# A change to a kernel

A Trainium2 kernel in raw Bass. Each change is traced through the code before it is run; then its result is given, and at the end why.

## The inputs

From the reference program:

~~~python
D_MODEL = 1024
BATCH = 1
SEQ = 128
DEPTH = 2
DEC_BATCH = 1
DEC_SEQ = 256
PAST_LEN = 128
GRID_W = 64
N_EVEN = (DEPTH + 1) // 2
N_ODD = DEPTH // 2
EPS = 1e-6
GN_EPS = 64e-5
ROPE_BASE = 10000.0
Q_BLOCK = 128
H_A = 4
DK_A = 64
DV_A = 128
ALPHA_RANK = 16
GATE_NORM = 16.0
CHUNK = 64
H_B = 8
N_B = 64
W_LORA = 64
A_LORA = 64
G_LORA = 128
H_C = 8
Q_RANK = 256
KV_RANK = 128
NOPE_C = 64
ROPE_C = 32
DV_C = 64
H_D = 4
DH_D = 64
DV_D = 128
N_EXPERTS = 16
N_GROUPS = 4
EXPERTS_PER_GROUP = N_EXPERTS // N_GROUPS
TOP_K = 2
D_FF_EXPERT = 512
MIX_WIDTH = H_A * DV_A + H_B * N_B
EVEN_SPLITS = (H_A * DK_A, H_A * DK_A, H_A * DV_A, H_A * DV_A, 2 * ALPHA_RANK,
               H_B * N_B, H_B * N_B, H_B * N_B, 2 * W_LORA, 2 * A_LORA, G_LORA)
ODD_SPLITS = (Q_RANK, KV_RANK, ROPE_C, H_D * 2 * DH_D, H_D * 2 * DH_D, H_D * DV_D)
EVEN_COLS = sum(EVEN_SPLITS)
ODD_COLS = sum(ODD_SPLITS)
kernel_name = 'hybrid_diffusion_prefix_trunk_step'
~~~

The reference program's inputs, by name, type and shape:

~~~text
x_prompt: float32 [1, 128, 1024]
x_sample: float32 [1, 256, 1024]
state_gla: float32 [1, 1, 2, 4, 64, 128]
state_rwkv: float32 [1, 1, 2, 8, 64, 64]
cache_mla_ckv: float32 [1, 1, 128, 128]
cache_mla_krope: float32 [1, 1, 128, 32]
cache_diff_k: float32 [1, 1, 4, 2, 128, 64]
cache_diff_v: float32 [1, 1, 4, 128, 128]
c: float32 [1, 1024]
c_ctx: float32 [1024]
norm_g: float32 [2, 2, 1024]
w_mod: float32 [2, 1024, 6144]
b_mod: float32 [2, 6144]
ev_w_in: float32 [1, 1024, 3488]
gla_a_up: float32 [1, 2, 16, 256]
gla_a_b: float32 [1, 2, 256]
gla_o_g: float32 [1, 128]
rw_w0: float32 [1, 2, 512]
rw_w2: float32 [1, 2, 64, 512]
rw_a0: float32 [1, 2, 512]
rw_a2: float32 [1, 2, 64, 512]
rw_g2: float32 [1, 128, 512]
rw_kk: float32 [1, 512]
rw_ka: float32 [1, 512]
rw_rk: float32 [1, 8, 64]
rw_gn_g: float32 [1, 512]
rw_gn_b: float32 [1, 512]
ev_w_out: float32 [1, 1024, 1024]
od_w_in: float32 [1, 1024, 1952]
mla_qa_g: float32 [1, 256]
mla_q_up: float32 [1, 256, 768]
mla_kva_g: float32 [1, 128]
mla_kv_up: float32 [1, 128, 1024]
mla_qn_g: float32 [1, 96]
mla_kn_g: float32 [1, 96]
diff_qn_g: float32 [1, 64]
diff_kn_g: float32 [1, 64]
diff_lam: float32 [1, 4, 64]
diff_subln_g: float32 [1, 128]
od_w_out: float32 [1, 1024, 1024]
moe_w_router: float32 [1024, 16]
moe_b_router: float32 [16]
moe_w_gate: float32 [2, 16, 1024, 512]
moe_w_up: float32 [2, 16, 1024, 512]
moe_w_down: float32 [2, 16, 512, 1024]
~~~

## The kernel

This version passes the check below. Parts that the changes do not touch are left out, as marked.

~~~python
import math
from contextlib import ExitStack
import concourse.bass as bass
from concourse import mybir
F32 = mybir.dt.float32
I32 = mybir.dt.int32
ALU = mybir.AluOpType
ACT = mybir.ActivationFunctionType
AX = mybir.AxisListType
P = 128
D = 1024
KD = D // P
# ... lines 13 to 21 left out
CHUNK = KD * 512
EWL, EAA, EGL, EAL, EKB, ER, EQ, EK_, EVB, EV, EG, EVEN = 0, 128, 256, 384, 416, 928, 1440, 1696, 1952, 2464, 2976, 3488
# ... lines 24 to 69 left out
def bc(ap, axis, n):
    a = ap.unsqueeze(axis)
    shape = list(a.shape)
    shape[axis] = n
    return a.broadcast_to(shape)
def build(nc, io, known):
    seen = {}
    count = {"pe": 0, "act": 0, "dve": 0, "pool": 0}
    with ExitStack() as ctx:
# ... lines 79 to 81 left out
        def sem(name):
            if name not in sems:
                sems[name] = ctx.enter_context(nc.semaphore(name))
            return sems[name]
        for e in count:
            sem(e)
        def tick(engine, *name):
            count[engine] += 1
            if name:
                seen[name] = (engine, count[engine])
            return sem(engine), 1
        def when(*name):
            engine, value = known.get(name, ("pe", 1)) if known is not None else ("pe", 1)
            if known and name not in known:
                raise KeyError(name)
            return sem(engine), value
# ... lines 98 to 105 left out
        PB = ctx.enter_context(nc.psum_tensor("PB", [P, 8, 512], F32))
# ... lines 107 to 125 left out
        def C(name, lo=0, n=None):
            s, w = _C[name]
            return cst[:, s + lo:s + (w if n is None else lo + n)]
# ... lines 129 to 138 left out
        ident = C("ident")
# ... lines 140 to 148 left out
        E = take(2 * EVEN).rearrange("p (t n) -> p t n", t=2)
# ... lines 150 to 155 left out
        SG = take(2 * 512).rearrange("p (d h n) -> p d h n", d=2, h=4)
# ... lines 157 to 159 left out
        G4 = take(4 * 512).rearrange("p (h n) -> p h n", h=4)
        TQ = take(4 * 512)
        TT = TQ.rearrange("p (j a n) -> p j a n", j=4, a=4)
        RH, UU, WW = [TQ[:, 512 * n:512 * n + 512].rearrange("p (h n) -> p h n", h=8) for n in range(3)]
        X8 = take(512).rearrange("p (h n) -> p h n", h=8)
        XT8 = take(512).rearrange("p (h n) -> p h n", h=8)
        T18 = take(512).rearrange("p (h n) -> p h n", h=8)
        LJ8 = take(512).rearrange("p (h n) -> p h n", h=8)
        QT, MT, SM = X8, LJ8, T18
# ... lines 169 to 176 left out
        stg = G4[:, 0, :].rearrange("p (h n) -> p h n", h=8)
        def place(h):
            return 4 * (h // 4) + 2 * (h % 2) + h // 2 % 2
        TURN = (0, 1, 4, 5)
        BIAS = [(33, 65), (64, 34)]
        spare = ring[:, 2 * CHUNK:3 * CHUNK]
        LA = spare[:, 0:1024].rearrange("p (t n) -> p t n", t=2)
        tg = spare[:, 1024:1792].rearrange("p (a n) -> p a n", a=3)
        GT = spare[:, 1792:2304].rearrange("p (a h n) -> p a h n", a=2, h=4)
# ... lines 186 to 191 stand in the diff
        order = [(0, 2, 1), (0, 1, 2)]
        take = carve(0)
        O = take(3 * ODD).rearrange("p (t n) -> p t n", t=3)
        rowsO = take(NROW_O)
# ... lines 196 to 308 left out
        def _(sp):
# ... lines 310 to 319 left out
            def weights(l, m, e, place, landed):
                sp.dma_start(wplace[place], io["w_moe"][l][m][bass.ds(e, 1)].rearrange("e p n -> (e p) n")).then_inc(landed, 16)
# ... lines 322 to 326 left out
            def up_w(L, l, i, c, b, e):
                sp.wait_ge(*steps_of(L, "gu", i, c - 2))
# ... lines 329 to 334 left out
            def experts(l):
# ... lines 336 to 361 left out
                sp.wait_ge(*steps_of(L, "gu", None, 0))
# ... lines 363 to 381 left out
                with sp.If(n_extra > 0):
                    X = extra_loop[l]
                    sp.wait_ge(*steps_of(L, "gu", None, NE - 1))
                    sp.wait_ge(*steps_of(L, "dn", None, NE - 1))
                    with sp.Fori(0, NX) as i:
                        e = nc.sync.value_load(xtab[0:1, bass.ds(i + NE, 1)], min_val=0, max_val=NE - 1)
                        for m in range(3):
                            sp.wait_ge(*steps_of(X, ("ga", "gu", "dn")[m], i, -1))
                            weights(l, m, e, PLACE[0][m], X["land"][0][m])
                        sp.wait_ge(*steps_of(X, "xT_p", i, -1))
                        sp.dma_start(xb[0:CAP, 0, :], Xd[bass.ds(i * CAP + XROW, CAP), :]).then_inc(X["rows"][0][0], 16)
                    sp.wait_ge(*steps_of(X, "gu", None, NX - 1))
                    sp.wait_ge(*steps_of(X, "dn", None, NX - 1))
# ... lines 395 to 397 left out
                for n, item in enumerate(stream[first:first + len(mods_gap)]):
                    sp.wait_ge(*steps_of(L, ("ga", "gu", "ga")[n], None, NE - (2, 2, 1)[n]))
# ... lines 400 to 417 left out
        def _(pool):
# ... lines 419 to 422 left out
            nc.gpsimd.memset(SG, 0.0).then_inc(*tick("pool", "SG0"))
# ... lines 424 to 436 left out
            dma(brout[:, :], io["b_router"].partition_broadcast(P), "ld_router")
            dma(wrout[:, :], io["w_router"], "ld_router")
            def mul(out, a, b, *name):
# ... lines 440 to 459 stand in the diff
                mul(tg[:, 1, :], tg[:, 1, :], E[:, i, EK_:EK_ + 256], "gqk", g, n)
                mul(tg[:, 2, :], tg[:, 2, :], E[:, i, EK_:EK_ + 256], "gend", g, n)
            def gla_kept(g, n, d, step):
                c = (step, 1 - step)[d]
                if step:
                    pool.wait_ge(*when("gS", g, n, 0))
                else:
                    pool.wait_ge(*when("g_dec", g, n))
                    if n:
                        pool.wait_ge(*when("gS", g, n - 1, 1))
                dec = small[:, 16:24].rearrange("p (h c) -> p h c", c=2)[:, :, c]
                mul(kept, SG[:, d, :, :], bc(dec, 2, 128), "kept", g, n, step)
            def prep(g, n, a, name, i):
                pool.wait_ge(*when(name, g, n))
                k = tok[n % 2]
                rows = kkn[:, i, :] if a == 0 else E[:, i, ER:ER + 512]
                mul(k[:, a, :], k[:, a, :], rows, "tok" + name, g, n)
            def all_units(g):
                for n, (i, d) in enumerate(units[g]):
                    lvl = C("lvl0") if d == 0 else C("lvl1")
                    more = n + 1 < len(units[g])
# ... lines 481 to 486 stand in the diff
                            gla_kept(g, n, d, 0)
                        if v == 4 and more:
                            prep(g, n + 1, 0, "e_exc", units[g][n + 1][0])
# ... lines 490 to 495 left out
            for d in range(2):
                dma(io["new_state_gla"][d].rearrange("h k v -> k h v"), SG[0:64, d, :, :], "st_gla")
# ... lines 498 to 502 left out
            for d in range(2):
                for e in range(2):
                    dma(SG[64 * e:64 * e + 64, d, :, :], io["state_gla"][d].rearrange("h k v -> k h v"), "ld_sg")
# ... lines 506 to 558 left out
        def _(pe):
            reader = [None] * 8
            def claim(b, *name):
                if reader[b] is not None:
                    pe.wait_ge(*when(*reader[b]))
                reader[b] = name
            def mm(out, lhsT, rhs, start=True, stop=True, **k):
                return nc.tensor.matmul(out, lhsT, rhs, start=start, stop=stop, **k)
# ... lines 567 to 588 left out
            def spread_gates(l, s, ns=range(4)):
                for n in ns:
# ... lines 591 to 593 left out
                    mm(PB[:, bank, :], C("ones"), diag[s][:, n, :]).then_inc(*tick("pe", "spread", l, s, n))
# ... lines 595 to 688 left out
            def lora_T(g, i):
                pe.wait_ge(*when("lora", g, i))
                claim(6 + i, "loT", g, i)
                for j, (c0, n) in enumerate([(EWL, 128), (EAA, 128), (EGL, 128), (EAL, 32)]):
                    ins = tp(PB[0:n, 6 + i, 128 * j:128 * j + 128], E[:, i, c0:c0 + n])
# ... lines 694 to 700 left out
            def gla_sums(g, n):
                i, d = units[g][n]
                inc, rest = (C("le"), C("gt")) if d == 0 else (C("ge"), C("lt"))
# ... lines 704 to 708 left out
            def totals(g, n):
# ... lines 710 to 712 left out
                claim(1, "e_wc", g, n)
                for h in range(8):
                    both(lambda c, r: mm(PB[64 - 64 * c:128 - 64 * c, 1, 16 + h:17 + h], lw[r, 64 * h:64 * h + 64], C("ones")[r, 0:1]))
                for h in range(4):
# ... lines 717 to 757 stand in the diff
                ins.then_inc(*tick("pe", "gr", g, n, step))
            def both(op):
                for c in range(2):
                    ins = op(c, slice(64 * c, 64 * c + 64))
                return ins
            def prep(g, n, part, banks):
                i, d = units[g][n]
                u = (g, n)
                inc, exc = (C("le"), C("lt")) if d == 0 else (C("ge"), C("gt"))
                if part == 0:
# ... lines 768 to 770 left out
                    rows = [slice(64 * d, 64 * d + 64), slice(64 - 64 * d, 128 - 64 * d)]
                    for m, bank in enumerate(banks):
                        row = BIAS[d][m]
                        mm(PB[:, bank, :], ident[rows[m], row:row + 1].broadcast_to([64, P]), aup[rows[m], :], True, False)
# ... lines 775 to 782 left out
                claim(banks[1], "e_dec", *u)
                mm(PB[:, banks[1], :], inc, lw).then_inc(*tick("pe", "sum_inc", *u))
            def turns(g, n):
                k = tok[n % 2]
# ... lines 787 to 803 stand in the diff
                    for jj in range(2):
                        T = TT[:, 2 * q + jj, :, :]
                        for a in range(2):
                            for b in range(2):
                                k = slice(64 * b, 64 * b + 64)
                                ins = both(lambda c, r: mm(PB[r, first + b, 256 * jj + 128 * a:256 * jj + 128 * a + 128],
                                                           T[k, 2 + a, r], T[k, 0:2, r]))
# ... lines 811 to 828 stand in the diff
                at = 256 * (h // 2 % 2) + 128 * a + 64 * ar
# ... lines 830 to 865 stand in the diff
                    between(2 * v - 2)
                    for q in range(2):
                        pe.wait_ge(*when("T1", g, n, q, v))
# ... lines 869 to 877 stand in the diff
                k = tok[n % 2]
                for q in range(2):
                    pe.wait_ge(*when("XT", g, n, q, 5))
                    claim(q, "W", g, n, q)
                    for m in range(4):
                        h = 4 * q + 2 * (m % 2) + m // 2
                        ins = both(lambda c, r: mm(PB[r, q, 64 * m:64 * m + 64], XT8[r, 4 * q + m, :],
                                                   k[r, 0, 64 * h:64 * h + 64]))
                    ins.then_inc(*tick("pe", "ww", g, n, q))
                    pe.wait_ge(*when("RH", g, n))
                    claim(4 + q, "U", g, n, q)
                    product(4 + q, 0, q, XT8, RH).then_inc(*tick("pe", "uu", g, n, q))
                claim(2, "S", g, n, 1)
                claim(3, "Y", g, n)
                for h in range(8):
                    both(lambda c, r: mm(PB[64 - 64 * c:128 - 64 * c, 2, 64 * h:64 * h + 64], k[r, 3, 64 * h:64 * h + 64],
# ... lines 894 to 900 stand in the diff
                                         skip_group_check=True))
                gla_read(g, n, 1)
                claim(1, "MT", g, n)
                for q in range(2):
                    pe.wait_ge(*when("W", g, n, q))
                    for h in range(4 * q, 4 * q + 4):
                        both(lambda c, r: mm(PB[r, 1, 64 * h:64 * h + 64], WW[r, place(h), :], k[r, 2, 64 * h:64 * h + 64]))
                        ins = both(lambda c, r: mm(PB[r, 0, 64 * h:64 * h + 64], WW[r, place(h), :], masked(h, 0, 1)[r, :], False,
                                                   h == 7, skip_group_check=True))
                ins.then_inc(*tick("pe", "maps", g, n))
                for q in range(2):
                    pe.wait_ge(*when("U", g, n, q))
                    for h in range(4 * q, 4 * q + 4):
                        both(lambda c, r: mm(PB[64 - 64 * c:128 - 64 * c, 2, 64 * h:64 * h + 64], k[r, 2, 64 * h:64 * h + 64],
                                             UU[r, place(h), :], False, False, skip_group_check=True))
                        both(lambda c, r: mm(PB[r, 3, 64 * h:64 * h + 64], masked(h, 0, 1)[r, :], UU[r, place(h), :], False, False,
                                             skip_group_check=True))
            def chain(g, n, step):
                i, d = units[g][n]
                c = (step, 1 - step)[d]
                r = slice(64 * c, 64 * c + 64)
# ... lines 922 to 927 left out
                for h in range(8):
                    new = mm(PB[64 - 64 * c:128 - 64 * c, 2, 64 * h:64 * h + 64], MT[r, h, :], state[r, h, :], False, h == 7,
                             skip_group_check=True)
                    out = mm(PB[r, 3, 64 * h:64 * h + 64], QT[r, h, :], state[r, h, :], False, h == 7, skip_group_check=True)
                new.then_inc(*tick("pe", "ms", g, n, step))
# ... lines 933 to 999 left out
            def gate_up(L, i, c, b, cap, places=None):
# ... lines 1001 to 1004 left out
                for m in range(2):
# ... lines 1006 to 1015 left out
                    ins.then_inc(L["S"][("ga", "gu")[m]], 1)
# ... lines 1017 to 1029 left out
            def down(L, i, c, b, cap):
# ... lines 1031 to 1035 left out
                for h in range(2):
                    lo, hi = (slice(FS * h, FS * h + FS), slice(YS + 128 * h, YS + 128 * h + 128)) if cap == CAP else \
                        (slice(256 * h, 256 * h + 256), slice(512 + 256 * h, 768 + 256 * h))
                    for k in range(KF):
                        at = cap * k if cap == CAP else 128 * (k % 2) + 64 * (k // 2)
                        ins = strips(6 + h, hidT[:, b, at:at + cap], cap, w[:, k, :], lo, hi, k == 0, k == KF - 1)
                ins.then_inc(L["S"]["dn"], 1)
            def experts(l):
# ... lines 1044 to 1073 left out
                with pe.If(n_extra > 0):
                    X = extra_loop[l]
# ... lines 1076 to 1101 left out
            def heads_up(n):
# ... lines 1103 to 1112 left out
                ins.then_inc(*tick("pe", "up", n))
# ... lines 1114 to 1128 left out
            def attend():
# ... lines 1130 to 1154 left out
                def values(u):
                    vs = operands(u)[2]
                    pe.wait_ge(*when("probT", u))
                    claim(4 + u % 2, "ov", u)
                    w = 64 if units[u][1] < 8 else 128
                    for k, v in enumerate(vs):
                        ins = mm(PB[:, 4 + u % 2, 0:w], probT[:, u % 2, k, :], v, k == 0, k == len(vs) - 1)
                    ins.then_inc(*tick("pe", "pv", u))
# ... lines 1163 to 1228 left out
            for g, tiles in enumerate(((0,), (1, 2))):
# ... lines 1230 to 1252 left out
                def mods_beside(n):
# ... lines 1254 to 1257 left out
                    for ln in mods_chunk.get(n, ()):
# ... lines 1259 to 1271 left out
                for n in range(len(units[g])):
                    last = n + 1 == len(units[g])
                    turns(g, n)
                    if n:
                        chain(g, n - 1, 1)
                    gram(g, n)
                    levels(g, n, last)
# ... lines 1279 to 1284 stand in the diff
                    pe.wait_ge(*when("S", g, n, 1))
                    states_T("state_out", SR)
                else:
                    even_gate(1, 1, 5, "omix", 1, 1)
# ... lines 1289 to 1303 left out
        def _(act):
            def step(ins, *name):
                ins.then_inc(*tick("act", *name))
                act.wait_ge(sem("act"), count["act"])
            def fn(out, in_, f, *name, **k):
                step(nc.scalar.activation(out, in_, f, **k), *name)
# ... lines 1310 to 1324 left out
            def square(l, s, t, *ready):
                act.wait_ge(*when(*ready))
# ... lines 1327 to 1362 left out
            def heads_raw(n):
                kind, j = head_items[n]
                act.wait_ge(*when("up", n))
# ... lines 1366 to 1442 left out
            def gla_sums(g, n):
                s = 1.0 / 16
                act.wait_ge(*when("gcum", g, n))
                if n:
                    act.wait_ge(*when("gu", g, n - 1, 1))
# ... lines 1448 to 1450 left out
            def totals(g, n):
                act.wait_ge(*when("totals", g, n))
                if n:
                    act.wait_ge(*when("kept", g, n - 1, 1))
# ... lines 1455 to 1458 left out
            def gla_turn(g, n):
                act.wait_ge(*when("gT", g, n))
                if n:
                    act.wait_ge(*when("gr", g, n - 1, 1))
                fn(GT.rearrange("p a h n -> p (a h n)"), PB[:, 7, :], ACT.Copy, "GT", g, n)
            def prep(g, n, part, banks):
                u, k, d = (g, n), tok[n % 2], units[g][n][1]
                if part == 0:
# ... lines 1467 to 1469 left out
                    fn(tmpE[0], PB[:, banks[0], :], ACT.Tanh, "lw", *u, scale=0.5)
# ... lines 1471 to 1473 left out
                    fn(tmpE[1], PB[:, banks[1], :], ACT.Tanh, "aa", *u, scale=0.5)
                elif part == 1:
# ... lines 1476 to 1478 left out
                    fn(k[:, 0, :], PB[:, banks[0], :], ACT.Exp, "e_exc", *u, scale=-RW / 2, bias=C("bias", 3 * d, 1))
                    act.wait_ge(*when("sum_inc", *u))
                    fn(k[:, 1, :], PB[:, banks[1], :], ACT.Exp, "e_inc", *u, scale=-RW / 2, bias=C("bias", 3 * d + 2, 1))
                else:
                    act.wait_ge(*when("rates", *u))
                    fn(tmpE[1], PB[:, banks[1], :], ACT.Exp, "e_dec", *u, scale=RW / 2, bias=C("bias", 3 * d + 1, 1))
            def turns(g, n):
                for j in (0, 2):
                    act.wait_ge(*when("tT", g, n, j))
                    fn(TT[:, j, :, :].rearrange("p a n -> p (a n)"), PB[:, TURN[j], :], ACT.Copy, "TT", g, n, j)
# ... lines 1489 to 1504 stand in the diff
                        gla_turn(g, n)
                        if g and last:
                            silu_gate(1, 0)
# ... lines 1508 to 1514 left out
            def chain_out(g, n):
                act.wait_ge(*when("yy", g, n, 1))
                fn(yR[:, units[g][n][0], :], PB[:, 3, :], ACT.Copy, "Y", g, n)
            def solve(g, n, first):
                for q in range(2):
                    act.wait_ge(*when("ww", g, n, q))
                    fn(set_of(WW, q), PB[:, q, 0:256], ACT.Copy, "W", g, n, q, scale=-1.0)
                if first[n]:
                    act.wait_ge(*when("gr", g, n, 1))
                    fn(oG[:, units[g][n][0], :], PB[:, 6, :], ACT.Copy, "gout", g, n)
                act.wait_ge(*when("maps", g, n))
                fn(QT.rearrange("p h n -> p (h n)"), PB[:, 0, :], ACT.Copy, "QT", g, n)
# ... lines 1527 to 1530 left out
            def silu_gate(g, i):
                fn(E[:, i, EG:EG + 512], E[:, i, EG:EG + 512], ACT.Silu, "siluG", g, i)
            def rows_copy(L, i, c, b):
                act.wait_ge(*steps_of(L, "xT_p", i, c))
                act.wait_ge(*steps_of(L, "gu", i, c - L["k"]))
                nc.scalar.activation(xT[:, b, 0:4 * CAP], PB[:, 0, 0:4 * CAP], ACT.Copy).then_inc(L["S"]["xT_a"], 1)
# ... lines 1537 to 1541 left out
            def store(L, i, c, b, row, cap):
# ... lines 1543 to 1545 left out
                nc.scalar.activation(yb[:, b, 0:n], PB[:, 6, 0:n], ACT.Copy).then_inc(L["S"]["y_a"], 1)
# ... lines 1547 to 1557 left out
            def experts(l):
                L = base_loop[l]
                rows_copy(L, None, 0, 0)
                nc.scalar.activation(xT[:, 0, 4 * CAP:8 * CAP], PB[:, 1, 0:4 * CAP], ACT.Copy).then_inc(L["S"]["xT_v"], 1)
# ... lines 1562 to 1581 left out
                with act.If(n_extra > 0):
                    X = extra_loop[l]
# ... lines 1584 to 1589 left out
                    act.wait_ge(*stores_of(X, X["stores"][0][0], X["stores"][1], None, NX - 1))
# ... lines 1591 to 1661 left out
            for l in range(2):
                if l == 1:
# ... lines 1664 to 1675 left out
                    for u in range(16, 48):
# ... lines 1677 to 1688 left out
                        scale = (96 if m < 8 else 64) ** -0.5
# ... lines 1690 to 1724 left out
        def _(dve):
            V = nc.vector
            def step(ins, *name):
                ins.then_inc(*tick("dve", *name))
                dve.wait_ge(sem("dve"), count["dve"])
            def tt(out, a, b, op, *name):
                step(V.tensor_tensor(out, a, b, op), *name)
# ... lines 1732 to 1806 left out
            def keys(g, i):
                kk, tmp = kkn[:, i, :], T18.rearrange("p h n -> p (h n)")
                tt(kk, E[:, i, EKB:EKB + 512], R(rowsE, "rw_kk"), ALU.mult)
# ... lines 1810 to 1813 left out
            def bonus(g, i):
                tmp = T18.rearrange("p h n -> p (h n)")
                tt(tmp, E[:, i, ER:ER + 512], E[:, i, EKB:EKB + 512], ALU.mult)
                tt(tmp, tmp, R(rowsE, "rw_rk"), ALU.mult)
                red(bon[:, i, :], h8(tmp))
            def gla_rates(g, i):
                dve.wait_ge(*when("ln", g, i))
                stt(LA[:, i, :], PB[:, 6 + i, :], 0.0, zab[:, i, :], ALU.min, ALU.subtract, "la", g, i)
            def gla_att(g, n):
                tri = C("tri0" if units[g][n][1] == 0 else "tri1", 64, 64)
                dve.wait_ge(*when("gA", g, n))
                tt(att, PB[:, 6, 0:256].rearrange("p (h n) -> p h n", h=4), bc(tri, 1, 4), ALU.mult, "gatt", g, n)
            def gla_state(g, n, step):
                d = units[g][n][1]
                dve.wait_ge(*when("kept", g, n, step))
# ... lines 1829 to 1837 stand in the diff
                tt(oG[:, i, :], oG[:, i, :], PB[:, 6, :], ALU.add, "gout", g, n)
            def prep(g, n, part):
                i, d = units[g][n]
                u, k = (g, n), tok[n % 2]
                if part == 0:
                    dve.wait_ge(*when("aa", *u))
                    if n > 1:
                        dve.wait_ge(*when("ms", g, n - 2, 0))
                    stt(k[:, 2, :], tmpE[1], 1.0, kkn[:, i, :], ALU.add, ALU.mult)
                elif part == 1:
                    stt(k[:, 3, :], tmpE[1], -1.0, R(rowsE, "rw_ka"), ALU.add, ALU.mult, "rates", *u)
                elif part == 2:
                    stt(k[:, 3, :], k[:, 3, :], 2.0, E[:, i, EKB:EKB + 512], ALU.add, ALU.mult)
                elif part == 3:
# ... lines 1852 to 1854 left out
                else:
# ... lines 1856 to 1858 left out
                    tt(k[:, 1, :], k[:, 1, :], E[:, i, ER:ER + 512], ALU.mult, "toke_inc", *u)
            def turns(g, n):
                for j in (1, 3):
                    dve.wait_ge(*when("tT", g, n, j))
                    cp(TT[:, j, :, :].rearrange("p a n -> p (a n)"), PB[:, TURN[j], :], "TT", g, n, j)
# ... lines 1864 to 1869 stand in the diff
                    for b in range(2):
# ... lines 1871 to 1892 stand in the diff
                    if v == 1:
                        mod_chunk(*mods_unit[g, n], 6)
                    if v > 2 and not last:
                        prep(g, n + 1, v - 3)
# ... lines 1897 to 1908 left out
            def solve(g, n, first):
# ... lines 1910 to 1916 left out
                tt(MT, bc(C("eye"), 1, 8), PB[:, 1, :].rearrange("p (h n) -> p h n", h=8), ALU.add, "MT", g, n)
            def chain(g, n, step, first):
                i, d = units[g][n]
                c = (step, 1 - step)[d]
                r = slice(64 - 64 * c, 128 - 64 * c)
                new = SM if step == 0 else SR
                wc = small[:, 32:40]
                dve.wait_ge(*when("ms", g, n, step))
# ... lines 1925 to 1999 left out
            def route(l):
                at = [0]
# ... lines 2002 to 2038 left out
                place = v16(PB[:, 3, 0:48])
# ... lines 2040 to 2089 left out
            def rows_copy(L, i, c, b):
                dve.wait_ge(*steps_of(L, "xT_p", i, c))
                dve.wait_ge(*steps_of(L, "gu", i, c - L["k"]))
                V.tensor_copy(xT[:, b, 4 * CAP:8 * CAP], PB[:, 1, 0:4 * CAP]).then_inc(L["S"]["xT_v"], 1)
            def hidden(L, i, c, b, cap):
                dve.wait_ge(*steps_of(L, "silu", i, c))
                dve.wait_ge(*steps_of(L, "gu", i, c))
                dve.wait_ge(*steps_of(L, "hT_p", i, c - L["k"]))
                n = FS if cap == CAP else FF // 2
                V.tensor_tensor(hid[:, b, 0:n], sil[:, b, 0:n], PB[:, 4 + b, 0:n], ALU.mult).then_inc(L["S"]["hid"], 1)
# ... lines 2100 to 2102 left out
                V.tensor_copy(hidT[:, b, 0:KF * cap], PB[:, 0, 0:KF * cap]).then_inc(L["S"]["hT_v"], 1)
# ... lines 2104 to 2107 left out
                V.tensor_copy(yb[:, b, n:2 * n], PB[:, 7, 0:n]).then_inc(L["S"]["y_v"], 1)
            def experts(l):
# ... lines 2110 to 2135 left out
                with dve.If(n_extra > 0):
                    X = extra_loop[l]
# ... lines 2138 to 2560 left out
~~~

## The check

Each version is built for the chip and then run in the instruction-level simulator with its race detector on. The run must end, and the outputs must be finite and agree with the reference within bounds. A version can fail by a data race, a semaphore race, a deadlock, NaN or inf, wrong values, a read of memory that it has not written, or a refusal by the build. The simulator fills memory that was never written with NaN and refuses most reads of bytes that still belong to an earlier tile.

## Change 1, to the kernel above

~~~diff
--- before.py
+++ after.py
@@ -186,6 +186,9 @@
         att = spare[:, 2304:2560].rearrange("p (h n) -> p h n", h=4)
         kept = spare[:, 2560:3072].rearrange("p (h n) -> p h n", h=4)
         zab = spare[:, 3072:4096].rearrange("p (t n) -> p t n", t=2)
+        GF = spare[:, 3072:3584].rearrange("p (b q j n) -> p b q j n", b=2, q=2, j=2)
+        def far(c):
+            return slice(64 - 64 * c, 128 - 64 * c)
         xn = tokm.rearrange("p (b c) n -> p b (c n)", b=2)
         gated = G4[:, 0, :]
         sqb = arena[:, 22352:22352 + D]
@@ -440,20 +443,22 @@
                 nc.gpsimd.tensor_tensor(out, a, b, ALU.mult).then_inc(*tick("pool", *name))
             def level_blocks(g, n, q, v, lvl):
                 w = (g, n, q)
-                bab = G4[:, 2 * q:2 * q + 2, :].rearrange("p b (j n) -> p b j n", j=2)[:, :, :, 0:64]
                 m4 = slice(4 * q, 4 * q + 4)
-                pool.wait_ge(*when("G", *w))
                 if v > 1:
                     pool.wait_ge(*when("t1", *w, v - 1))
-                elif n:
-                    pool.wait_ge(*when("ms", g, n - 1, 1))
-                mul(LJ8[:, m4, :].rearrange("p (b j) n -> p b j n", b=2), bab,
+                else:
+                    pool.wait_ge(*when("GF", g, n))
+                    if n:
+                        pool.wait_ge(*when("ms", g, n - 1, 1))
+                mul(LJ8[:, m4, :].rearrange("p (b j) n -> p b j n", b=2), GF[:, :, q, :, :],
                     bc(bc(lvl[:, 64 * v:64 * v + 64], 1, 2), 1, 2), "LJ", *w, v)
-                if v == 1:
-                    XT = XT8[:, m4, :]
-                    mul(XT.rearrange("p (b j) n -> p b j n", b=2), bab, bc(bc(lvl[:, 0:64], 1, 2), 1, 2))
-                    pool.wait_ge(sem("pool"), count["pool"])
-                    nc.gpsimd.tensor_tensor(XT, bc(C("eye"), 1, 4), XT, ALU.subtract).then_inc(*tick("pool", "XT", *w, 0))
+            def first_blocks(g, n, q, lvl):
+                w, XT = (g, n, q), XT8[:, 4 * q:4 * q + 4, :]
+                bab = G4[:, 2 * q:2 * q + 2, :].rearrange("p b (j n) -> p b j n", j=2)[:, :, :, 0:64]
+                pool.wait_ge(*when("G", *w))
+                mul(XT.rearrange("p (b j) n -> p b j n", b=2), bab, bc(bc(lvl[:, 0:64], 1, 2), 1, 2))
+                pool.wait_ge(sem("pool"), count["pool"])
+                nc.gpsimd.tensor_tensor(XT, bc(C("eye"), 1, 4), XT, ALU.subtract).then_inc(*tick("pool", "XT", *w, 0))
             def gla_rows(g, n, i):
                 pool.wait_ge(*when("g_exp", g, n))
                 mul(tg[:, 0, :], tg[:, 0, :], E[:, i, EQ:EQ + 256])
@@ -481,6 +486,9 @@
                     for v in range(1, 6):
                         for q in range(2):
                             level_blocks(g, n, q, v, lvl)
+                        if v == 1:
+                            for q in range(2):
+                                first_blocks(g, n, q, lvl)
                         if v == 2:
                             gla_rows(g, n, i)
                         if v == 3:
@@ -717,41 +725,32 @@
                     for e in range(2):
                         ins = mm(PB[64 * e:64 * e + 64, 1, 2 * h:2 * h + 2], la[:, 64 * h:64 * h + 64], C("half"))
                 ins.then_inc(*tick("pe", "totals", g, n))
-            def gla_turn(g, n):
-                pe.wait_ge(*when("gqk", g, n))
-                claim(7, "GT", g, n)
-                for a in range(2):
-                    for h in range(4):
-                        ins = both(lambda c, r: mm(PB[r, 7, 256 * a + 64 * h:256 * a + 64 * h + 64], tg[r, a, 64 * h:64 * h + 64],
-                                                   ident[r, r]))
-                ins.then_inc(*tick("pe", "gT", g, n))
-            def gla_att(g, n):
-                pe.wait_ge(*when("GT", g, n))
-                claim(6, "gatt", g, n)
-                for h in range(4):
-                    ins = both(lambda c, r: mm(PB[r, 6, 64 * h:64 * h + 64], GT[r, 1, h, :], GT[r, 0, h, :]))
-                ins.then_inc(*tick("pe", "gA", g, n))
-            def gla_add(g, n, step):
+            def gla_turn(a, h):
+                return both(lambda c, r: mm(PB[r, 7, 256 * a + 64 * h:256 * a + 64 * h + 64], tg[r, a, 64 * h:64 * h + 64],
+                                            ident[r, r]))
+            def gla_att(h):
+                return both(lambda c, r: mm(PB[r, 6, 64 * h:64 * h + 64], GT[r, 1, h, :], GT[r, 0, h, :]))
+            def gla_values(i, h):
+                both(lambda c, r: mm(PB[r, 6, 128 * h:128 * h + 128], att[r, h, :], E[r, i, EV + 128 * h:EV + 128 * h + 128],
+                                     h == 0, False, skip_group_check=True))
+            def gla_add(g, n):
                 i, d = units[g][n]
-                r = slice(64, 128) if (step, 1 - step)[d] else slice(0, 64)
-                if step == 0:
-                    pe.wait_ge(*when("gend", g, n))
-                claim(7, "gS", g, n, step)
+                pe.wait_ge(*when("gend", g, n))
+                pe.wait_ge(*when("RH", g, n))
+                claim(7, "gS", g, n, 0)
                 for h in range(4):
                     for e in range(2):
-                        ins = mm(PB[64 * e:64 * e + 64, 7, 128 * h:128 * h + 128], tg[r, 2, 64 * h:64 * h + 64],
-                                 E[r, i, EV + 128 * h:EV + 128 * h + 128])
-                ins.then_inc(*tick("pe", "gu", g, n, step))
+                        for step in range(2):
+                            r = slice(64, 128) if (step, 1 - step)[d] else slice(0, 64)
+                            out = (7, 128 * h) if step == 0 else (4 + h // 2, 256 + 128 * (h % 2))
+                            ins = mm(PB[64 * e:64 * e + 64, out[0], out[1]:out[1] + 128], tg[r, 2, 64 * h:64 * h + 64],
+                                     E[r, i, EV + 128 * h:EV + 128 * h + 128])
+                            if (h, e) == (3, 1):
+                                ins.then_inc(*tick("pe", "gu", g, n, step))
             def gla_read(g, n, step):
                 i, d = units[g][n]
                 r = slice(64, 128) if (step, 1 - step)[d] else slice(0, 64)
-                if step == 0:
-                    pe.wait_ge(*when("gatt", g, n))
-                    claim(6, "gout", g, n)
-                    for h in range(4):
-                        both(lambda c, r: mm(PB[r, 6, 128 * h:128 * h + 128], att[r, h, :], E[r, i, EV + 128 * h:EV + 128 * h + 128],
-                                             h == 0, False, skip_group_check=True))
-                else:
+                if step:
                     pe.wait_ge(*when("gS", g, n, 0))
                 for h in range(4):
                     ins = mm(PB[r, 6, 128 * h:128 * h + 128], GT[r, 0, h, :], SG[r, d, h, :], False, h == 3, skip_group_check=True)
@@ -787,17 +786,18 @@
                 pe.wait_ge(*when("tokm", g, n))
                 pe.wait_ge(*when("toke_exc", g, n))
                 pe.wait_ge(*when("toke_inc", g, n))
+                if n:
+                    pe.wait_ge(*when("gS", g, n - 1, 1))
                 for j in range(4):
                     claim(TURN[j], "TT", g, n, j)
                     for a in range(4):
                         ins = tp(PB[:, TURN[j], 128 * a:128 * a + 128], k[:, a, 128 * j:128 * j + 128])
                     ins.then_inc(*tick("pe", "tT", g, n, j))
             def gram(g, n):
+                for j in range(4):
+                    pe.wait_ge(*when("TT", g, n, j))
+                gram_low(g, n)
                 for q in range(2):
-                    for j in (2 * q, 2 * q + 1):
-                        pe.wait_ge(*when("TT", g, n, j))
-                    if q:
-                        gram_low(g, n)
                     first = (6, 4)[q]
                     for b in range(2):
                         claim(first + b, "G", g, n, q)
@@ -811,18 +811,39 @@
                     ins.then_inc(*tick("pe", "gram", g, n, q))
             def gram_low(g, n):
                 for b in range(2):
-                    claim(2 + b, "L0", g, n, 1)
+                    claim(2 + b, "GF", g, n)
                 for j in range(4):
                     T = TT[:, j, :, :]
                     for b in range(2):
                         k = slice(64 * b, 64 * b + 64)
-                        ins = both(lambda c, r: mm(PB[r, 2 + b, 64 * j:64 * j + 64], T[k, 0, r], T[k, 2, r]))
+                        ins = both(lambda c, r: mm(PB[far(c), 2 + b, 64 * j:64 * j + 64], T[k, 0, r], T[k, 2, r]))
                 ins.then_inc(*tick("pe", "gramL", g, n))
+                for j in range(4):
+                    T = TT[:, j, :, :]
+                    for b in range(2):
+                        k = slice(64 * b, 64 * b + 64)
+                        ins = both(lambda c, r: mm(PB[far(c), 2 + b, 256 + 64 * j:320 + 64 * j], T[k, 2, r], T[k, 0, r]))
+                ins.then_inc(*tick("pe", "gramF", g, n))
             def product(bank, at, q, left, right):
                 for m in range(4):
                     ins = both(lambda c, r: mm(PB[r, bank, at + 64 * m:at + 64 * m + 64], left[r, 4 * q + m, :],
                                                right[r, 4 * q + m, :]))
                 return ins
+            def level_first(q, beside):
+                for m in range(4):
+                    ins = both(lambda c, r: mm(PB[r, q, 64 * m:64 * m + 64], LJ8[far(c), 4 * q + m, :], X8[far(c), 4 * q + m, :]))
+                    if beside:
+                        beside(q, m)
+                return ins
+            def level_second(q, v, *w):
+                for m in range(4):
+                    at = 4 * q + m
+                    if v < 5:
+                        low = both(lambda c, r: mm(PB[far(c), q, 256 + 64 * m:320 + 64 * m], XT8[r, at, :], T18[r, at, :]))
+                    up = both(lambda c, r: mm(PB[r, 4 + q, 64 * m:64 * m + 64], T18[r, at, :], XT8[r, at, :]))
+                if v < 5:
+                    low.then_inc(*tick("pe", "dx", *w, q, v))
+                up.then_inc(*tick("pe", "dxt", *w, q, v))
             def values(i, h):
                 return E[:, i, EVB + 64 * h:EVB + 64 * h + 64]
             def masked(h, a, ar):
@@ -830,36 +851,57 @@
                 return G4[:, 2 * (h // 4) + h % 2, at:at + 64]
             def levels(g, n, last):
                 i, d = units[g][n]
-                def between(q):
+                def rh_beside(q, m):
+                    h = 4 * q + 2 * (m % 2) + m // 2
+                    ins = both(lambda c, r: mm(PB[r, 4 + q, 256 + 64 * m:320 + 64 * m], masked(h, 1, 0)[r, :], values(i, h)[r, :]))
+                    if (q, m) == (1, 3):
+                        ins.then_inc(*tick("pe", "rh", g, n))
+                def turn_beside(q, m):
+                    ins = gla_turn(q, m)
+                    if (q, m) == (1, 3):
+                        ins.then_inc(*tick("pe", "gT", g, n))
+                def att_beside(q, m):
                     if q == 0:
+                        ins = gla_att(m)
+                        if m == 3:
+                            ins.then_inc(*tick("pe", "gA", g, n))
+                def values_beside(q, m):
+                    if m % 2 == 0:
+                        gla_values(i, 2 * q + m // 2)
+                def ready(v):
+                    if v == 2:
                         for p in range(2):
                             pe.wait_ge(*when("G", g, n, p))
-                        claim(2, "RH", g, n)
-                        for h in range(8):
-                            ins = both(lambda c, r: mm(PB[r, 2, 64 * place(h):64 * place(h) + 64], masked(h, 1, 0)[r, :],
-                                                       values(i, h)[r, :]))
-                        ins.then_inc(*tick("pe", "rh", g, n))
+                    if v == 3:
+                        pe.wait_ge(*when("gqk", g, n))
+                        claim(7, "GT", g, n)
+                    if v == 4:
+                        pe.wait_ge(*when("GT", g, n))
+                        claim(6, "gatt", g, n)
+                    if v == 5:
+                        pe.wait_ge(*when("gatt", g, n))
+                        claim(6, "gout", g, n)
+                beside = {2: rh_beside, 3: turn_beside, 4: att_beside, 5: values_beside}
+                def between(q):
                     if q == 1 and not last:
                         prep(g, n + 1, 0, (2, 3))
                     if q == 2:
                         mod_columns(*mods_unit[g, n], 6, 0)
-                    if q == 3:
-                        gla_turn(g, n)
                     if q == 5:
-                        gla_att(g, n)
-                        gla_add(g, n, 0)
+                        gla_add(g, n)
                         if not last:
                             prep(g, n + 1, 1, (2, 3))
-                    if q == 7:
+                    if q == 8:
                         gla_read(g, n, 0)
                 totals(g, n)
                 mod_rows(*mods_unit[g, n], 0, 6)
                 for v in range(1, 6):
+                    ready(v)
                     for q in range(2):
                         pe.wait_ge(*when("X", g, n, q, v - 1))
                         pe.wait_ge(*when("LJ", g, n, q, v))
                         claim(q, "T1", g, n, q, v)
-                        product(q, 0, q, LJ8, X8).then_inc(*tick("pe", "t1", g, n, q, v))
+                        level_first(q, beside.get(v)).then_inc(*tick("pe", "t1", g, n, q, v))
                         if (v, q) == (1, 0):
                             mod_rows(*mods_unit[g, n], 1, 6)
                             gla_sums(g, n)
@@ -869,9 +911,8 @@
                         pe.wait_ge(*when("XT", g, n, q, v - 1))
                         if v < 5:
                             claim(q, "X", g, n, q, v)
-                            product(q, 256, q, XT8, T18).then_inc(*tick("pe", "dx", g, n, q, v))
                         claim(4 + q, "XT", g, n, q, v)
-                        product(4 + q, 0, q, T18, XT8).then_inc(*tick("pe", "dxt", g, n, q, v))
+                        level_second(q, v, g, n)
                     between(2 * v - 1)
             def solve(g, n):
                 i, d = units[g][n]
@@ -894,7 +935,6 @@
                                          values(i, h)[r, :], h == 0, False, skip_group_check=True))
                     both(lambda c, r: mm(PB[r, 3, 64 * h:64 * h + 64], masked(h, 1, 1)[r, :], values(i, h)[r, :], h == 0, False,
                                          skip_group_check=True))
-                gla_add(g, n, 1)
                 claim(0, "QT", g, n)
                 for h in range(8):
                     both(lambda c, r: mm(PB[r, 0, 64 * h:64 * h + 64], k[r, 1, 64 * h:64 * h + 64], ident[r, r], h == 0, False,
@@ -1279,6 +1319,7 @@
                     solve(g, n)
                     chain(g, n, 0)
                 chain(g, n, 1)
+                pe.wait_ge(*when("gS", g, n, 1))
                 end("pe", f"units{g}")
                 if g == 0:
                     even_gate(0, 0, 7, "omix", 0, 0)
@@ -1489,16 +1530,19 @@
             def set_of(ap, q):
                 return ap[:, 4 * q:4 * q + 4, :].rearrange("p h n -> p (h n)")
             def levels(g, n, last):
+                act.wait_ge(*when("gramF", g, n))
+                fn(GF.rearrange("p b q j n -> p b (q j n)"), PB[:, 2:4, 256:512], ACT.Copy, "GF", g, n)
                 totals(g, n)
                 for v in range(1, 6):
                     for q in range(2):
                         act.wait_ge(*when("t1", g, n, q, v))
                         fn(set_of(T18, q), PB[:, q, 0:256], ACT.Copy, "T1", g, n, q, v)
                     if v == 1:
-                        act.wait_ge(*when("rh", g, n))
-                        fn(RH.rearrange("p h n -> p (h n)"), PB[:, 2, :], ACT.Copy, "RH", g, n, scale=-1.0)
                         mod_row(*mods_unit[g, n], 6, 0)
                         gla_sums(g, n)
+                    if v == 2:
+                        act.wait_ge(*when("rh", g, n))
+                        fn(RH.rearrange("p (q m) n -> p q (m n)", q=2), PB[:, 4:6, 256:512], ACT.Copy, "RH", g, n, scale=-1.0)
                     if v == 2 and not last:
                         prep(g, n + 1, 0, (2, 3))
                     if v == 3:
@@ -1829,9 +1873,11 @@
                 dve.wait_ge(*when("gu", g, n, step))
                 if step:
                     dve.wait_ge(*when("gr", g, n, 1))
+                    tt(SG[:, d, :, :].rearrange("p (b j) n -> p b (j n)", b=2), kept.rearrange("p (b j) n -> p b (j n)", b=2),
+                       PB[:, 4:6, 256:512], ALU.add, "gS", g, n, step)
                 else:
                     dve.wait_ge(*when("gr", g, n, 0))
-                tt(SG[:, d, :, :], kept, PB[:, 7, :].rearrange("p (h n) -> p h n", h=4), ALU.add, "gS", g, n, step)
+                    tt(SG[:, d, :, :], kept, PB[:, 7, :].rearrange("p (h n) -> p h n", h=4), ALU.add, "gS", g, n, step)
             def gla_out(g, n):
                 i = units[g][n][0]
                 dve.wait_ge(*when("gr", g, n, 1))
@@ -1864,6 +1910,13 @@
             def gram(g, n):
                 d = units[g][n][1]
                 tri, lvl_t = (C("tri0"), C("lvl1")) if d == 0 else (C("tri1"), C("lvl0"))
+                dve.wait_ge(*when("gramL", g, n))
+                for q in range(2):
+                    X = X8[:, 4 * q:4 * q + 4, :]
+                    tt(X.rearrange("p (b j) n -> p b j n", b=2),
+                       PB[:, 2:4, 128 * q:128 * q + 128].rearrange("p b (j n) -> p b j n", j=2),
+                       bc(bc(lvl_t[:, 0:64], 1, 2), 1, 2), ALU.mult, "L0", g, n, q)
+                    tt(X, bc(C("eye"), 1, 4), X, ALU.subtract, "X", g, n, q, 0)
                 for q in range(2):
                     first = (6, 4)[q]
                     dve.wait_ge(*when("gram", g, n, q))
@@ -1871,22 +1924,18 @@
                         tt(G4[:, 2 * q + b, :].rearrange("p (x n) -> p x n", x=4),
                            PB[:, first + b, :].rearrange("p (x n) -> p x n", x=4), bc(tri, 1, 4), ALU.mult,
                            *(("G", g, n, q) if b else ()))
-                    dve.wait_ge(*when("gramL", g, n))
-                    X = X8[:, 4 * q:4 * q + 4, :]
-                    tt(X.rearrange("p (b j) n -> p b j n", b=2),
-                       PB[:, 2:4, 128 * q:128 * q + 128].rearrange("p b (j n) -> p b j n", j=2),
-                       bc(bc(lvl_t[:, 0:64], 1, 2), 1, 2), ALU.mult, "L0", g, n, q)
-                    tt(X, bc(C("eye"), 1, 4), X, ALU.subtract, "X", g, n, q, 0)
             def levels(g, n, last):
                 for v in range(1, 6):
                     if v == 4:
                         gla_att(g, n)
-                    for q in range(2):
-                        m4 = slice(4 * q, 4 * q + 4)
-                        if v < 5:
+                    if v < 5:
+                        for q in range(2):
+                            m4 = slice(4 * q, 4 * q + 4)
                             dve.wait_ge(*when("dx", g, n, q, v))
                             tt(X8[:, m4, :], X8[:, m4, :], PB[:, q, 256:512].rearrange("p (h n) -> p h n", h=4),
                                ALU.subtract, "X", g, n, q, v)
+                    for q in range(2):
+                        m4 = slice(4 * q, 4 * q + 4)
                         dve.wait_ge(*when("dxt", g, n, q, v))
                         tt(XT8[:, m4, :], XT8[:, m4, :], PB[:, 4 + q, 0:256].rearrange("p (h n) -> p h n", h=4),
                            ALU.subtract, "XT", g, n, q, v)
~~~

### Trace

1. The diff, in order.
 - `GF` is placed on `spare[3072:3584]`, which is tile 0 of `zab`; `far(c)` is added.
 - Pool: `LJ8` is built from `GF`. `XT` level 0 moves to `first_blocks`, which keeps the `G` wait.
 - PE: `gla_turn` and `gla_att` are split per head, and `gla_values` is new. `gla_add` does both steps: step 0 in bank 7, step 1 in banks 4 and 5, columns 256:512.
 - `turns` waits `gS` of unit n-1. `gram_low` runs first and fills banks 2 and 3 twice (`gramL` columns 0:256, `gramF` 256:512).
 - `level_first` and `level_second` use far halves. RH goes to banks 4 and 5, columns 256:512, at v=2. `gla_read` moves to `between(8)`.
 - `gla_add(…, 1)` leaves `solve`; a `gS` wait is added before `end`.
 - ACT copies `GF` and reads RH from banks 4:6.
 - DVE reads step 1 of `gS` from banks 4:6, makes `L0` before `G`, and does both `X` before both `XT`.

2. Layout of `GF`. For b=0, j=3, `gramF` writes columns 256+192 = 448:512, and the view `(q j)` gives q=1, j=1. `X8` takes columns `128*q` from the same order. In the old form `bab` came from `T[k, 2, r]` against `T[k, 0, r]`, and the new matmul has those operands. The copy is [128, 2, 256] on both sides. Shapes and values agree.

3. Halves. `X8` and `LJ8` lie in `far(c)`. `level_first` contracts over `far(c)` and writes `PB[r]`, so `T18` is in `r`. The low product contracts `XT8[r]` with `T18[r]` and writes `far(c)`, where `X8` is updated. `up` stays in `r`. Each lhsT and rhs share their partitions. Closed.

4. Does `GF` overwrite a live buffer? A later `GF` follows `gramF` of unit n, while the old `LJ` v=5 was waited on by PE before `t1` of n-1, so Pool's last read is ordered. For `zab`, `gla_rates` reads it; its call site is left out, so its order before the first `GF` cannot be shown here.

5. Aliases. `QT` is `X8`: the PE reads it in `chain(g, n-1, 1)`, before `gram(g, n)`, and DVE writes after `gramL`. `MT` is `LJ8`: at v=1 Pool waits `when("ms", g, n - 1, 1)` for n>0. `XT8` is rewritten only after `G`, later than `uu` of n-1. Those orders hold.

6. Can the moved waits form a ring? At v=2 PE needs `G`, which DVE makes from `gram`. At v=3 PE needs `gqk`, made by Pool after `LJ` v=2. At v=4 PE needs `GT`, made by ACT after `T1` v=3. At v=5 PE needs `gatt`, whose `gA` is increased at v=4, q=0, m=3. `gla_add` at `between(5)` needs `RH`, which ACT issues at v=2. Every producer is earlier. No ring appears.

7. Accumulation in bank 6: `gla_values` runs h=0,1 at q=0 and h=2,3 at q=1, starting only at h=0. `gla_read(g, n, 0)` follows at `between(8)` with start False. `mod_columns` uses bank 6 at `between(2)`, before this group. Bits survive.

8. Banks 2 and 3, g=0, n=0. PE issues 16 `gramL` matmuls; the last carries `ins.then_inc(*tick("pe", "gramL", g, n))`. With no wait, 16 further matmuls write columns 256:512 of the same banks on both partition halves. DVE does `dve.wait_ge(*when("gramL", g, n))` and reads `PB[:, 2:4, 0:128]`, then 128:256. Does anything hold the remaining PE writes until that read ends, or the read until `gramF`? The only `gramF` wait is ACT's. The claims `claim(2 + b, "GF", g, n)` come before both loops. Columns are disjoint, but the Trainium skill's page on PSUM counts a collision by bank and 32-partition quadrant, whatever columns are touched. This pair is open in banks 2 and 3 in every unit.

9. The same pair against ACT: `GF` reads `PB[:, 2:4, 256:512]` after `gramF`, while DVE may still do `L0` for q=1 in those banks. ACT does not wait for `L0`. Two readers on one bank and quadrant also collide by that page.

10. Banks 4 and 5 at v=2. `rh` is increased at (q, m) = (1, 3) of the first stage. ACT copies `T1` for q=0 and q=1, then RH from banks 4:6. PE, freed by `T1` and `XT` of v=1, runs `level_second` with `up` in `PB[r, 4 + q, 64 * m…]`. The claim on 4+q names reader `XT`, not `RH`. So the ACT read and PE write share a bank with no order between them.

11. The writes to those banks have the same gap. `rh_beside` makes no claim: at v=2, q=0 PE holds `X` of v=1, while DVE now does `XT` of v=1 from bank 4 afterwards. `gla_add` at `between(5)` waits `RH` and `gend` but not `XT` of v=3, and writes banks 4 and 5.

12. By bytes these places are sound. RH columns were last read for `G`, waited in `ready(2)`; step 1 of `gS` goes over RH after the `RH` wait; `turns` waits `gS` before overwriting. Only the bank rule is broken.

13. Weighing. Values, aliases and progress hold on the printed lines. The first fault to be met is DVE's `L0` read after `gramL` while PE still writes `gramF` in banks 2 and 3; RH and step 1 of `gla_add` repeat it. The forecast is a PSUM bank conflict, with the doubt that a detector working by bytes alone would let all of them through.

Verdict before the run: it fails with a data race (chance of passing: 37 in 100).

### Result

The version failed with a data race.

~~~text
PsumBankConflict: PSUM bank conflict (core 0): DVE READ(PB) and the earlier PE WRITE(PB) both use PSUM bank 2, partitions 0-31, and nothing orders them: the earlier instruction is PE instruction #182 and engine DVE is only synchronized with PE instructions through #172.
Prior Instruction I-1472 :  PE Matmult out=[dt.float32@PB_set+1408:[[4096, 64], [1, 64]]] in=[dt.float32@arena_set+21392:[[27272, 64], [1, 64]], dt.float32@arena_set+21648:[[27272, 64], [1, 64]]] start_tensor_calc=True stop_tensor_calc=True tile_size=(64, 64) tile_position=(0, 0) 
Current Instruction I-12657 : DVE TensorTensor wait:S[pe]>=32 out=[dt.float32@arena_set+22352:[[27272, 128], [1, 256]]] in=[dt.float32@PB_set+1024:[[4096, 128], [512, 2], [1, 128]], dt.float32@cst_set+1026:[[2269, 128], [0, 2], [0, 2], [1, 64]]] op=AluOpType.mult  update:S[dve]++1
~~~

## Trying a fix

Step 8: DVE `L0`, synchronized through PE #172, meets PE #182, a `gramF` write, in bank 2. DVE must wait `gramF`. Steps 9 to 11 need `L0`, `RH` and `XT` waits. Also `gA` ticks before the earlier `t1` matmul, so its count arrives too soon; `t1` must tick first.

~~~diff
--- before.py
+++ after.py
@@ -738,4 +738,6 @@
                 pe.wait_ge(*when("gend", g, n))
                 pe.wait_ge(*when("RH", g, n))
+                for q in range(2):
+                    pe.wait_ge(*when("XT", g, n, q, 3))
                 claim(7, "gS", g, n, 0)
                 for h in range(4):
@@ -830,10 +832,11 @@
                                                right[r, 4 * q + m, :]))
                 return ins
-            def level_first(q, beside):
+            def level_first(q, beside, *w):
                 for m in range(4):
                     ins = both(lambda c, r: mm(PB[r, q, 64 * m:64 * m + 64], LJ8[far(c), 4 * q + m, :], X8[far(c), 4 * q + m, :]))
+                    if m == 3:
+                        ins.then_inc(*tick("pe", "t1", *w))
                     if beside:
                         beside(q, m)
-                return ins
             def level_second(q, v, *w):
                 for m in range(4):
@@ -902,5 +905,7 @@
                         pe.wait_ge(*when("LJ", g, n, q, v))
                         claim(q, "T1", g, n, q, v)
-                        level_first(q, beside.get(v)).then_inc(*tick("pe", "t1", g, n, q, v))
+                        if v == 2:
+                            claim(4 + q, "RH", g, n)
+                        level_first(q, beside.get(v), g, n, q, v)
                         if (v, q) == (1, 0):
                             mod_rows(*mods_unit[g, n], 1, 6)
@@ -1532,4 +1537,5 @@
             def levels(g, n, last):
                 act.wait_ge(*when("gramF", g, n))
+                act.wait_ge(*when("L0", g, n, 1))
                 fn(GF.rearrange("p b q j n -> p b (q j n)"), PB[:, 2:4, 256:512], ACT.Copy, "GF", g, n)
                 totals(g, n)
@@ -1911,5 +1917,5 @@
                 d = units[g][n][1]
                 tri, lvl_t = (C("tri0"), C("lvl1")) if d == 0 else (C("tri1"), C("lvl0"))
-                dve.wait_ge(*when("gramL", g, n))
+                dve.wait_ge(*when("gramF", g, n))
                 for q in range(2):
                     X = X8[:, 4 * q:4 * q + 4, :]
~~~

`L0` now follows every write to banks 2 and 3, and `GF` follows `L0`. In banks 4 and 5 each PE write follows the last read, and `gA` counts its own matmul. Every new wait is on work issued earlier, so no ring shows. The risk is the left-out place of DVE's `gla_state` calls: a step 1 read after `turns`, or a hidden reader of `U`, could still fail. A pass is more likely than not. Chance of passing: 73 in 100.

The patched version passed the check.

The run confirms that the conflict on banks 2 and 3 is gone and that the added waits close no ring; the patched version was not run on a chip. The patch cures the fault and keeps the change. It gives up the overlap of `L0` with the `gramF` matmuls and with the `GF` copy. PE could instead wait for `L0` before the second loop of `gram_low`; no run tried that. No run tested the `RH`, `XT` or `t1` hunks alone.

## Why change 1 failed

The deciding rule is that a conflict is counted by bank and 32-partition quadrant, whatever the columns. The message applies it, and the Trainium skill's page on PSUM states it. Before the change `gram_low` wrote only the `L0` product into banks 2 and 3, and `gramL` was attached to its last matmul.

A chip would be harmed if the accesses overlap: the page reports `PSUM_COLLISION`, status 1004 and mostly wrong data for colliding readers.

The trace in hindsight. The forecast was right, and step 8 decided it. The result settles the doubt in step 13 about a detector that works by bytes alone.

Step 10 is loose in a detail. Its words "freed by `T1` and `XT` of v=1" are wrong if they are read as `T1` of v=1; the second stage at v=2 waits for `T1` of v=2, since the line is `pe.wait_ge(*when("T1", g, n, q, v))`. The RH gap remains, because in the failing version that stage waits for the RH copy at neither q.

Steps 9 to 11 hold by the code, though no run reported those conflicts. The patched version orders all of them.

The trace missed a slip in the counts. At v=4, q=0 `att_beside` takes its tick for `gA` before `level_first` returns and `t1` takes the next one, while the `t1` matmul is issued first. DVE's wait for `gA` could thus be met before the last `gla_att` matmuls, whose bytes it reads. So step 13 is false where it says that the values hold on the printed lines. No run reported this either; the patched version ticks `t1` first.

Step 4 left the `zab` order open on left-out lines, and the patch does not move `GF`.

To carry over. When a second matmul group is put into free columns of a PSUM bank after the increment that releases a reader of that bank, check by bank and 32-partition quadrant whether the group's writes and its own reader are ordered with the first reader.
